# A change to a kernel

A Trainium2 kernel in Tile for eight cores. Each change is traced through the code before it is run; then its result is given, and at the end why.

## The inputs

From the reference program:

~~~python
D_MODEL = 2048
BATCH = 1
SEQ = 256
DEPTH = 1
CHUNK = 64
EPS = 1e-6
MIX_WIDTH = D_MODEL
RET_HEAD_DIM = 128
RET_WIDTH = MIX_WIDTH // 2
RET_HEADS = RET_WIDTH // RET_HEAD_DIM
ROPE_BASE = 10000.0
SWA_HEAD_DIM = 64
SWA_WIDTH = MIX_WIDTH - RET_WIDTH
SWA_HEADS = SWA_WIDTH // SWA_HEAD_DIM
SWA_GQA_RATIO = 8
SWA_KV_HEADS = SWA_HEADS // SWA_GQA_RATIO
SWA_WINDOW = 128
WINDOW_CHUNKS = SWA_WINDOW // CHUNK
RET_COLS = 4 * RET_WIDTH
SWA_Q_COLS = SWA_HEADS * SWA_HEAD_DIM
SWA_KV_COLS = SWA_KV_HEADS * SWA_HEAD_DIM
SWA_COLS = SWA_Q_COLS + 2 * SWA_KV_COLS
IN_COLS = RET_COLS + SWA_COLS
D_FF = ((8 * D_MODEL // 3 + 255) // 256) * 256
CONV_WIDTH = 3
NEG_INF = -1e30
kernel_name = "hybrid_retention_swa_sink_convglu"
_drawn_inputs = setup_float32
def setup_float32(seed: int = 0) -> dict:
    key = jax.random.key(0)
    ks = jax.random.split(key, 13)
    f32 = jnp.float32
    nrm = lambda k, shape: jax.random.normal(k, shape, f32)
    return {
        "x": nrm(ks[0], (BATCH, SEQ, D_MODEL)),
        "ln1": 1.0 + 0.02 * nrm(ks[1], (DEPTH, D_MODEL)),
        "w_in": nrm(ks[2], (DEPTH, D_MODEL, IN_COLS)) * D_MODEL ** -0.5,
        "b_swa": 0.02 * nrm(ks[3], (DEPTH, SWA_COLS)),
        "ret_gn": 1.0 + 0.02 * nrm(ks[4], (DEPTH, RET_WIDTH)),
        "sinks": nrm(ks[5], (DEPTH, SWA_HEADS)),
        "w_out": nrm(ks[6], (DEPTH, MIX_WIDTH, D_MODEL)) * MIX_WIDTH ** -0.5,
        "ln2": 1.0 + 0.02 * nrm(ks[7], (DEPTH, D_MODEL)),
        "w_ffn_in": nrm(ks[8], (DEPTH, D_MODEL, 2 * D_FF)) * D_MODEL ** -0.5,
        "conv_w": nrm(ks[9], (DEPTH, CONV_WIDTH, D_FF)) * CONV_WIDTH ** -0.5,
        "conv_b": 0.02 * nrm(ks[10], (DEPTH, D_FF)),
        "w_ffn_out": nrm(ks[11], (DEPTH, D_FF, D_MODEL)) * D_FF ** -0.5,
        "ln_f": 1.0 + 0.02 * nrm(ks[12], (D_MODEL,)),
    }
def setup_float32(seed=0):
    import zlib
    import numpy as np
    out = dict(_drawn_inputs(seed))
    spreads = {}
    factors = {'ln1': 2.961,
     'b_swa': 12.85,
     'ret_gn': 6.66,
     'sinks': 64.0,
     'ln2': 10.507,
     'conv_b': 14.99,
     'ln_f': 8.467}
    for name, (base, spread) in spreads.items():
        noise = np.random.default_rng([zlib.crc32(name.encode()), seed]).standard_normal(out[name].shape)
        drawn = base * np.exp(spread * noise) if base else spread * noise
        out[name] = __import__('jax').numpy.asarray(drawn.astype(out[name].dtype))
    for name, factor in factors.items():
        out[name] = (out[name] * factor).astype(out[name].dtype)
    return out
def setup_inputs():
    return {k: jnp.asarray(v).astype(jnp.bfloat16) for k, v in setup_float32(0).items()}
~~~

## The kernel

This version passes the check below. Lines that stand in the diff are not repeated here, as marked.

~~~python
# ... lines 1 to 33 stand in the diff
    inv = 10000.0 ** (-np.arange(half, dtype=np.float64) / half)
    ang = np.arange(256, dtype=np.float64)[:, None] * inv[None, :]
    cs = np.stack([np.cos(ang), np.sin(ang)], axis=1)
    cs = cs.reshape(2, 128, 2, 64).transpose(1, 0, 2, 3).reshape(128, 256).astype(np.float32)
    lg = np.log1p(-np.exp2(-5.0 - np.arange(8, dtype=np.float64)))
    i = np.arange(128)
    dist = np.abs(i[:, None] - i[None, :])
    ok = (i[:, None] // 64) <= (i[None, :] // 64)
    sc = 128.0 ** -0.5
    diag = np.exp(lg[:, None, None] * dist) * ok * sc
    off = np.exp(lg[:, None, None] * (128 + i[None, None, :] - i[None, :, None])) * sc
# ... lines 45 to 76 stand in the diff
        sp = es.enter_context(tc.sbuf_pool(name="acts", bufs=1))
        tp = es.enter_context(tc.sbuf_pool(name="tmp", bufs=2))
        pp = es.enter_context(tc.psum_pool(name="ps", bufs=4))
        def pm(shape, dt, name):
            return pp.tile(shape, dt, tag="m", name=name)
# ... lines 82 to 143 stand in the diff
        nc.vector.tensor_copy(vt0[:], vps[:])
        ones_b = cp.tile([128, 1], BF, name="ones_b")
# ... lines 146 to 208 stand in the diff
        P1, P2, PO = [], [], []
        for h in range(2):
            P1.append(pb([128, 4, 128], F32, f"P1_{h}"))
            PO.append((pb if h == 0 else pm)([128, 4, 128], F32, f"PO_{h}"))
            P2.append((pb if h == 0 else pm)([128, 512], F32, f"P2_{h}"))
        def project(h, k):
            st, sk = k == 0, dict(skip_group_check=True)
            lt = xT[h][:, k, :]
            last = k == KI - 1
            nc.tensor.matmul(PO[h][:], lhsT=lt, rhs=win[:, k, 0:4, bass.ds(oth, 128)], start=st, stop=last)
            nc.tensor.matmul(P2[h][:, 256:384], lhsT=lt, rhs=win[:, k, 4, bass.ds(oth, 128)], start=st, stop=last, **sk)
            kv = win[:, k, 5, :].rearrange("p (a c) -> p a c", a=2)
# ... lines 221 to 254 stand in the diff
        nc.gpsimd.memset(p_sb[1][:], 0.0)
        qzs = [sp.tile([128, 2, 128], BF, name=f"qz{h}") for h in range(2)]
        for h in range(2):
            nc.gpsimd.memset(qzs[h][:], 0.0)
        def retention(h):
            P = P1[h][:].rearrange("p g c -> p (g c)")
            qk = P[:, 0:256].rearrange("p (a b c) -> p (a b) c", a=2, b=2)
            A = tp.tile([128, 2, 2, 64], F32, tag="rA", name=f"rA{h}")
            B = tp.tile([128, 2, 2, 64], F32, tag="rB", name=f"rB{h}")
            f4 = lambda t: t[:].rearrange("p a b c -> p (a b) c")
            nc.vector.tensor_tensor(out=f4(A), in0=qk, in1=csr[h][:, 0, :].unsqueeze(1).to_broadcast([128, 4, 64]), op=ALU.mult)
# ... lines 266 to 291 stand in the diff
                nc.tensor.matmul(sps[:, j, :], lhsT=kT_r[s][:, 1, :], rhs=qkT[:, 0, :], start=True, stop=True)
# ... lines 293 to 301 stand in the diff
            nc.vector.bn_aggr(mv[:], st[:])
# ... lines 303 to 316 stand in the diff
            sv = s[:].rearrange("p a b -> p (a b)")
            nc.vector.scalar_tensor_tensor(out=sv[:, 0:128], in0=P[:, 0:128], scalar=rs1[h], in1=bsw[:, 0:128], op0=ALU.mult, op1=ALU.add)
# ... lines 319 to 324 stand in the diff
            qz = qzs[h]
            nc.vector.tensor_copy(qz[0:64, 0, :], tps[0:64, 0, :])
            nc.vector.tensor_copy(qz[64:128, 1, :], tps[64:128, 0, :])
# ... lines 328 to 333 stand in the diff
            for hd in range(2):
                nc.tensor.matmul(sps[:, hd, c0:256], lhsT=im[:, 0:128], rhs=im[:, 128 + 256 * h + c0 : 128 + 256 * h + 256], start=True, stop=False, skip_group_check=True)
                if h:
                    nc.tensor.matmul(sps[:, hd, 64:128], lhsT=qz[:, hd, :], rhs=kT_s[0][:, 64:128], start=False, stop=False, skip_group_check=True)
                nc.tensor.matmul(sps[:, hd, 128:256], lhsT=qz[:, hd, :], rhs=kk[:], start=False, stop=True, skip_group_check=True)
            m0 = tp.tile([128, 2], F32, tag="m0", name=f"m0{h}")
            nc.vector.reduce_max(m0[:], sps[:, :, c0:256], axis=AXX)
# ... lines 341 to 347 stand in the diff
            for hd in range(2):
                nc.scalar.activation(p[:, hd, pc:], sps[:, hd, c0:256], ACT.Exp, bias=nm[:, hd : hd + 1], scale=0.125, accum_out=den[:, hd : hd + 1])
            ex = tp.tile([128, 2], F32, tag="ex", name=f"ex{h}")
            nc.scalar.activation(ex[:], es_[:], ACT.Exp)
            dn = tp.tile([128, 2], F32, tag="dn", name=f"dn{h}")
            nc.vector.tensor_tensor(out=dn[:], in0=den[:], in1=ex[:], op=ALU.add)
            rd = tp.tile([128, 2], F32, tag="rd", name=f"rd{h}")
            nc.vector.reciprocal(rd[:], dn[:])
            nb = h + 1
            pps = pm([128, 2, nb, 128], BF, f"ppt{h}")
            pT = tp.tile([128, 2, nb, 128], BF, tag="pT", name=f"pT{h}")
            for hd in range(2):
                for b in range(nb):
                    nc.tensor.transpose(pps[:, hd, b, :], p[:, hd, 128 * b : 128 * b + 128], idb)
                if hd == 0:
# ... lines 363 to 368 stand in the diff
                    nc.tensor.matmul(ops[:, hd, :], lhsT=pT[:, hd, b, :], rhs=sw[b + h + 1 - nb][:, 4, :], start=b == 0, stop=b == nb - 1)
            so = tp.tile([128, 2, 64], BF, tag="so", name=f"sout{h}")
            nc.vector.tensor_tensor(out=so[:], in0=ops[:], in1=rd[:].unsqueeze(2).to_broadcast([128, 2, 64]), op=ALU.mult)
# ... lines 372 to 398 stand in the diff
            nc.vector.tensor_copy(x1b[:], ps[:])
            qs = pm([128, 1], F32, f"qs{h}")
            for cb in range(2):
                nc.tensor.matmul(qs[:], lhsT=sq[:, cb, :], rhs=ones_b[:], start=cb == 0, stop=cb == 1)
            qf = tp.tile([128, 1], F32, tag="qf", name=f"qf{h}")
            nc.vector.tensor_copy(qf[:], qs[:])
            n = cc.remote_dma_broadcast_einops(sqall[h][:].unsqueeze(2), qf[:], remote_sem=cc.sems[4 + h], repeat="R p f -> S p R f")
            cc.wait_inc(cc.sems[4 + h], n, acquire=[sqall[h][:]])
# ... lines 407 to 416 stand in the diff
            nc.vector.reduce_sum(ss[:], sqall[h][:], axis=AXX)
# ... lines 418 to 504 stand in the diff
        final(1)
~~~

## The check

Each version is built for the chip and then run in the instruction-level simulator with its race detector on. The run must end, and the outputs must be finite and agree with the reference within bounds. A version can fail by a data race, a semaphore race, a deadlock, NaN or inf, wrong values, a read of memory that it has not written, or a refusal by the build. The simulator fills memory that was never written with NaN and refuses most reads of bytes that still belong to an earlier tile. Tile gives a tile its slot at its first write; tiles of one tag take their slots in the order in which the code first writes them, while other ready work may be reordered; a deadlock over slots is found when the kernel is built.

## Change 1, to the kernel above

~~~diff
--- before.py
+++ after.py
@@ -1,33 +1,38 @@
-import math
+import contextlib
 import ml_dtypes
 import numpy as np
 import concourse.bass as bass
+from concourse import mybir
 from concourse.kernels.custom_comms.operand import DstId, remote_transfer
 from concourse.libnrt import PhysicalAddress, get_dma_mask_from_physical, logical_to_physical_core_id
-from concourse import mybir
 ACT = mybir.ActivationFunctionType
 ALU = mybir.AluOpType
 AXX = mybir.AxisListType.X
 BF = mybir.dt.bfloat16
 F32 = mybir.dt.float32
 R8 = ("core_a", "core_b", "hbm")
+C8 = ("hbm", "core_a", "core_b")
 EPS = 1e-6
 D = 2048
 KT = 16
 KI = 8
 FS = 704
 NB = 6
+def col_block(r):
+    return (r % 2) * 4 + r // 2
 def input_shard_spec():
     return {
+        "x": (None, None, "hbm"),
         "w_in": (None, "hbm", None),
         "ln1": (None, "hbm"),
         "ret_gn": (None, R8),
         "sinks": (None, R8),
-        "w_out": (None, None, R8),
-        "ln2": (None, R8),
+        "w_out": (None, None, C8),
+        "ln2": (None, C8),
         "conv_w": (None, None, R8),
         "conv_b": (None, R8),
-        "w_ffn_out": (None, R8, None),
+        "w_ffn_out": (None, None, C8),
+        "ln_f": (C8,),
     }
 def _tables():
     half = 64
@@ -45,32 +50,28 @@
     dec = np.concatenate([off, diag], axis=2).astype(np.float32)
     dec = dec.reshape(8 * 128, 256)
     ident = np.eye(128, dtype=np.float32)
-    p = np.arange(128)
-    bm = ((p[:, None] % 16) == (p[None, :] % 16)).astype(np.float32) / float(D)
-    ind = np.zeros((2, 128), np.float32)
-    ind[0, :64] = 1
-    ind[1, 64:] = 1
-    mk = np.zeros((2, 2, 256), np.float32)
+    im = np.zeros((128, 640), np.float32)
+    im[0, :64] = 1
+    im[1, 64:128] = 1
     NEG = -1e30
-    mk[0, 0, 192:] = NEG
-    mk[1, 0, 192:] = NEG
-    mk[1, 1, 64:128] = NEG
-    mk = mk.transpose(1, 0, 2).reshape(2, 512)
-    im = np.zeros((128, 640), np.float32)
-    im[:2] = np.concatenate([ind, mk], axis=1)
-    return cs, dec, ident, bm, im
+    im[0, 128 + 192 : 128 + 256] = NEG
+    im[0, 384 + 192 : 384 + 256] = NEG
+    im[1, 384 + 64 : 384 + 128] = NEG
+    return cs, dec, ident, im
 def kernel(tc, ins, outs):
     nc = tc.nc
-    cs_np, dec_np, id_np, bm_np, im_np = _tables()
+    cs_np, dec_np, id_np, im_np = _tables()
     bf = lambda a: a.astype(ml_dtypes.bfloat16)
-    tf_d = nc.inline_tensor(np.concatenate([cs_np, id_np, bm_np], axis=1), name="tf_tab")
-    tb_d = nc.inline_tensor(bf(np.concatenate([id_np, im_np], axis=1)), name="tb_tab")
+    tf_d = nc.inline_tensor(np.concatenate([cs_np, id_np], axis=1), name="tf_tab")
+    id_d = nc.inline_tensor(bf(id_np), name="id_tab")
+    im_d = nc.inline_tensor(bf(im_np), name="im_tab")
     dec_d = nc.inline_tensor(bf(dec_np), name="dec_tab")
     x = ins["x"]
     w_in = ins["w_in"]
     pid_sp = nc.sync.partition_id()
     pid_e = nc.tensor.partition_id()
-    import contextlib
+    POOL = mybir.EngineType.Pool
+    SYNC = mybir.DependencyInfo(mybir.DependencyClass.Sync, mybir.DependencyReason.DATA)
     with contextlib.ExitStack() as es:
         wp = es.enter_context(tc.sbuf_pool(name="weights", bufs=1))
         cp = es.enter_context(tc.sbuf_pool(name="consts", bufs=1))
@@ -82,62 +83,66 @@
         def pb(shape, dt, name):
             return pp.tile(shape, dt, tag="p", name=name)
         xn = [sp.tile([128, 1024], BF, name=f"xn{h}") for h in range(2)]
-        tb = cp.tile([128, 768], BF, name="tb")
-        idb = tb[:, 0:128]
-        im = tb[:, 128:768]
+        idb_t = cp.tile([128, 128], BF, name="idb")
+        idb = idb_t[:]
         vec = cp.tile([64, 128], BF, name="vec")
-        nc.vector.memset(vec[:], 0.0)
+        nc.sync.dma_start(out=xn[0][:], in_=x[0, 0:128, :])
+        nc.scalar.dma_start(out=xn[1][:], in_=x[0, 128:256, :])
+        nc.sync.dma_start(out=idb, in_=id_d[:, :])
         nc.scalar.dma_start(out=vec[0:8, :], in_=ins["ln1"][0, :].rearrange("(k p) -> k p", p=128))
-        side = (pid_sp % 2) * 1024
-        nc.sync.dma_start(out=xn[0][:], in_=x[0, 0:128, bass.ds(side, 1024)])
-        nc.scalar.dma_start(out=tb[:], in_=tb_d[:, :])
-        nc.sync.dma_start(out=xn[1][:], in_=x[0, 128:256, bass.ds(side, 1024)])
+        nc.gpsimd.memset(vec[32:64, :], 0.0)
         win = wp.tile([128, KI, 6, 256], BF, tag="big", name="win")
         pair = pid_sp // 2
         wsrc = w_in[0, :, 0:5120].rearrange("(k p) (g m c) -> k p g m c", p=128, m=4, c=256)
         for k in range(KI):
             nc.sync.dma_start(out=win[:, k, 0:5, :], in_=wsrc[k, :, :, bass.ds(pair, 1), :].rearrange("p g m c -> p (g m) c"))
-            nc.sync.dma_start(out=win[:, k, 5, :], in_=w_in[0, 128 * k : 128 * k + 128, 5120:5376])
-        tf = cp.tile([128, 512], F32, name="tf")
-        nc.sync.dma_start(out=tf[:], in_=tf_d[:, :])
+            if k % 2:
+                nc.sync.dma_start(out=win[:, k - 1 : k + 1, 5, :], in_=w_in[0, 128 * k - 128 : 128 * k + 128, 5120:5376].rearrange("(k p) c -> p k c", p=128))
+        queue = []
+        def later(dst, src):
+            queue.append((dst, src))
+        gate = [None]
+        def issue(n):
+            for dst, src in queue[:n]:
+                d = nc.sync.dma_start(out=dst, in_=src)
+                if gate[0] is not None:
+                    tc.add_manual_dep(d.ins, gate[0].ins.name, SYNC, reason="load after an exchange")
+            del queue[:n]
+        tf = cp.tile([128, 384], F32, name="tf")
+        later(tf[:], tf_d[:, :])
         cs = tf[:, 0:256].rearrange("p (h a c) -> p h a c", h=2, a=2)
         idf = tf[:, 256:384]
-        bm = tf[:, 384:512]
         dec = cp.tile([128, 256], BF, name="dec")
-        nc.sync.dma_start(out=dec[:], in_=dec_d[bass.ds(pid_sp * 128, 128), :])
+        later(dec[:], dec_d[bass.ds(pid_sp * 128, 128), :])
+        im_t = cp.tile([128, 640], BF, name="im")
+        im = im_t[:]
+        later(im, im_d[:, :])
         bsw = cp.tile([128, 256], BF, name="bsw")
         kvh = pid_sp // 4
-        nc.sync.dma_start(out=bsw[:, 0:128], in_=ins["b_swa"][0, bass.ds(pid_sp * 128, 128)].partition_broadcast(128))
+        later(bsw[:, 0:128], ins["b_swa"][0, bass.ds(pid_sp * 128, 128)].partition_broadcast(128))
         for a in range(2):
-            nc.sync.dma_start(out=bsw[:, 128 + 64 * a : 192 + 64 * a], in_=ins["b_swa"][0, bass.ds(kvh * 64 + (1024 + 128 * a), 64)].partition_broadcast(128))
+            later(bsw[:, 128 + 64 * a : 192 + 64 * a], ins["b_swa"][0, bass.ds(kvh * 64 + (1024 + 128 * a), 64)].partition_broadcast(128))
         gnb = cp.tile([128, 128], BF, name="gnb")
-        nc.sync.dma_start(out=gnb[:], in_=ins["ret_gn"][0, :].partition_broadcast(128))
+        later(gnb[:], ins["ret_gn"][0, :].partition_broadcast(128))
         snk = cp.tile([128, 2], BF, name="snk")
-        nc.sync.dma_start(out=snk[:], in_=ins["sinks"][0, :].partition_broadcast(128))
-        nc.scalar.dma_start(out=vec[16:18, :], in_=ins["ln2"][0, :].rearrange("(k p) -> k p", p=128))
+        later(snk[:], ins["sinks"][0, :].partition_broadcast(128))
+        n_tables = len(queue)
+        wo = wp.tile([128, KT, 256], BF, name="wo")
+        for k0 in range(0, 16, 4):
+            later(wo[:, k0 : k0 + 4, :], ins["w_out"][0, 128 * k0 : 128 * k0 + 512, :].rearrange("(k p) c -> p k c", p=128))
+        later(vec[32:34, :], ins["ln2"][0, :].rearrange("(k p) -> k p", p=128))
         for j in range(4):
             src = ins["conv_w"][0, j, :] if j < 3 else ins["conv_b"][0, :]
-            r = 18 + 6 * j
-            nc.scalar.dma_start(out=vec[r : r + 5, :], in_=src[0:640].rearrange("(k p) -> k p", p=128))
-            nc.scalar.dma_start(out=vec[r + 5 : r + 6, 0:64], in_=src[640:704].unsqueeze(0))
-        wo = wp.tile([128, KT, 256], BF, name="wo")
-        for k0 in range(0, 16, 8):
-            nc.sync.dma_start(out=wo[:, k0 : k0 + 8, :], in_=ins["w_out"][0, 128 * k0 : 128 * k0 + 1024, :].rearrange("(k p) c -> p k c", p=128))
-        xs = [sp.tile([128, 256], BF, name=f"xs{h}") for h in range(2)]
-        for h in range(2):
-            nc.sync.dma_start(out=xs[h][:], in_=x[0, 128 * h : 128 * h + 128, bass.ds(pid_sp * 256, 256)])
+            r = 34 + 6 * j
+            later(vec[r : r + 5, :], src[0:640].rearrange("(k p) -> k p", p=128))
+            later(vec[r + 5 : r + 6, 0:64], src[640:704].unsqueeze(0))
+        n_out = len(queue) - n_tables
         wf = wp.tile([128, KT, 2, FS], BF, name="wf")
-        for c0, c1 in ((0, 384), (384, 704)):
+        for c0, c1 in ((0, 256), (256, 512), (512, 704)):
             for k0 in range(0, 16, 4):
                 for ab in range(2):
                     src = ins["w_ffn_in"][0, 128 * k0 : 128 * k0 + 512, bass.ds(pid_sp * FS + (5632 * ab + c0), c1 - c0)]
-                    nc.sync.dma_start(out=wf[:, k0 : k0 + 4, ab, c0:c1], in_=src.rearrange("(k p) c -> p k c", p=128))
-        wl = wp.tile([128, KT, 2, 64], BF, name="wl")
-        for k0 in range(0, 16, 4):
-            nc.gpsimd.tensor_copy(wl[:, k0 : k0 + 4], wf[:, k0 : k0 + 4, :, 640:704])
-        lnf = cp.tile([128, 256], BF, name="lnf")
-        for c in range(8):
-            nc.sync.dma_start(out=lnf[16 * c : 16 * c + 16, :], in_=ins["ln_f"][256 * c : 256 * c + 256].partition_broadcast(16))
+                    later(wf[:, k0 : k0 + 4, ab, c0:c1], src.rearrange("(k p) c -> p k c", p=128))
         vt0 = cp.tile([128, 8], F32, name="vt0")
         vps = pm([128, 8], BF, "vps")
         nc.tensor.transpose(vps[:], vec[0:8, :], idb[0:8, 0:8])
@@ -146,63 +151,68 @@
         nc.vector.memset(ones_b[:], 1.0)
         ones_f = cp.tile([128, 128], F32, name="ones_f")
         nc.vector.memset(ones_f[:], 1.0)
-        nhalf = cp.tile([128, 1], F32, name="nhalf")
+        nhalf = cp.tile([128, 2], F32, name="nhalf")
         nc.vector.memset(nhalf[:], -0.5)
-        snkf = cp.tile([128, 2], F32, name="snkf")
-        nc.gpsimd.tensor_copy(snkf[:], snk[:])
-        nsnk = cp.tile([128, 2], F32, name="nsnk")
-        nc.gpsimd.tensor_scalar(out=nsnk[:], in0=snk[:], scalar1=-1.0, scalar2=None, op0=ALU.mult)
-        gnh = cp.tile([128, 128], F32, name="gnh")
-        nc.gpsimd.tensor_scalar(out=gnh[:], in0=gnb[:], scalar1=0.5, scalar2=None, op0=ALU.mult)
-        def rsqrt_into(out, ms, name):
-            nc.gpsimd.tensor_tensor(out=out, in0=ms, in1=nhalf[: ms.shape[0], :], op=ALU.pow)
+        def rsqrt_into(out, ms):
+            return nc.gpsimd.tensor_tensor(out=out, in0=ms, in1=nhalf[:, 0 : ms.shape[1]], op=ALU.pow)
         ssqr = sp.tile([128, 2], F32, name="ssqr")
         prec = [sp.tile([128, 768], BF, name=f"prec{h}") for h in range(2)]
         mixall = [sp.tile([128, 8, 2, 128], BF, name=f"mixall{h}") for h in range(2)]
         hall = [sp.tile([128, 8, 2, 128], BF, name=f"hall{h}") for h in range(2)]
         sqall = [sp.tile([128, 8], F32, name=f"sqall{h}") for h in range(2)]
-        resid = [sp.tile([128, 256], BF, name=f"resid{h}") for h in range(2)]
-        rsb = [sp.tile([128, 8, 256], BF, name=f"rsb{h}") for h in range(2)]
-        fin = [sp.tile([128, 8, 256], BF, name=f"fin{h}") for h in range(2)]
-        shared = [ssqr, *prec, *mixall, *hall, *sqall, *resid, *rsb, *fin]
-        cc = es.enter_context(tc.collective(replica_groups=[list(range(8))], shared_outs=[t[:] for t in shared], sems=15))
+        gall = [[sp.tile([128, 8, 2, 128], BF, name=f"gall{h}{i}") for i in range(3)] for h in range(2)]
+        fin = [sp.tile([128, 8, 258], BF, name=f"fin{h}") for h in range(2)]
+        for h in range(2):
+            nc.gpsimd.memset(fin[h][:], 0.0)
+        shared = [ssqr, *prec, *mixall, *hall, *sqall, *gall[0], *gall[1], *fin]
+        cc = es.enter_context(tc.collective(replica_groups=[list(range(8))], shared_outs=[t[:] for t in shared], sems=17))
+        def core_of(arm, rank):
+            node = arm.logical - arm.logical % 8
+            pa = PhysicalAddress.from_phys(logical_to_physical_core_id(node + rank, 0, trn_type="TRN2"))
+            return pa, get_dma_mask_from_physical(arm.pa.phys, pa.phys)
         def to_partner(dst, src, sem):
-            for arm in tc.SwitchCoreId([mybir.EngineType.Pool], n=128):
-                node = arm.logical - arm.logical % 8
-                pa = PhysicalAddress.from_phys(logical_to_physical_core_id(node + (arm.logical % 8 ^ 1), 0, trn_type="TRN2"))
-                mask = get_dma_mask_from_physical(arm.pa.phys, pa.phys)
+            for arm in tc.SwitchCoreId([POOL], n=128):
+                pa, mask = core_of(arm, arm.logical % 8 ^ 1)
                 nq = bin(mask).count("1")
                 cc.remote_dma_fused(
-                    [remote_transfer(dst_ids=[DstId(rid=pa.rid, pnc=pa.pnc)], dma_engine_mask=mask, remote_sem=cc.sems[sem].sem, src=src[:], dst=dst[:])]
+                    [remote_transfer(dst_ids=[DstId(rid=pa.rid, pnc=pa.pnc)], dma_engine_mask=mask, remote_sem=cc.sems[sem].sem, src=src, dst=dst)]
                 )
-            cc.wait_inc(cc.sems[sem], nq, acquire=[dst[:]])
+            cc.wait_inc(cc.sems[sem], nq, acquire=[dst])
+        def allgather(dst, src, sem):
+            n = cc.remote_dma_broadcast_einops(dst, src, remote_sem=cc.sems[sem], repeat="R p f -> S p R f")
+            cc.wait_inc(cc.sems[sem], n, acquire=[dst])
         ssq = sp.tile([128, 2], F32, name="ssq")
         xT = []
         for h in range(2):
-            junk = sp.tile([128, D], BF, tag="part", bufs=2, name=f"junk{h}")
-            nc.scalar.activation(junk[:, 0:1024], xn[h][:], ACT.Square, accum_out=ssq[:, h : h + 1])
+            junk = tp.tile([128, 1024], BF, tag="junk", name=f"junk{h}")
+            nc.scalar.activation(junk[:], xn[h][:], ACT.Square, accum_out=ssq[:, h : h + 1])
             t = sp.tile([128, KI, 128], BF, name=f"xT{h}")
             ps = pm([128, KI, 128], BF, f"xtp{h}")
             for k in range(KI):
                 nc.tensor.transpose(ps[:, k, :], xn[h][:, 128 * k : 128 * k + 128], idb)
             nc.vector.tensor_tensor(out=t[:], in0=ps[:], in1=vt0[:].unsqueeze(2).to_broadcast([128, KI, 128]), op=ALU.mult)
             xT.append(t)
-        to_partner(ssqr, ssq, 12)
+        to_partner(ssqr[:], ssq[:], 12)
         ss1 = sp.tile([128, 2], F32, name="ss1")
         nc.gpsimd.tensor_tensor(out=ss1[:], in0=ssq[:], in1=ssqr[:], op=ALU.add)
         ms1 = sp.tile([128, 2], F32, name="ms1")
         nc.gpsimd.tensor_scalar(out=ms1[:], in0=ss1[:], scalar1=1.0 / D, scalar2=EPS, op0=ALU.mult, op1=ALU.add)
         rsq1 = sp.tile([128, 2], F32, name="rsq1")
-        nc.gpsimd.tensor_tensor(out=rsq1[:], in0=ms1[:], in1=nhalf[:].to_broadcast([128, 2]), op=ALU.pow)
+        rsqrt_into(rsq1[:], ms1[:])
         rsq1h = sp.tile([128, 2], F32, name="rsq1h")
         nc.gpsimd.tensor_scalar(out=rsq1h[:], in0=rsq1[:], scalar1=0.5, scalar2=None, op0=ALU.mult)
         rs1 = [rsq1[:, h : h + 1] for h in range(2)]
         rs1h = [rsq1h[:, h : h + 1] for h in range(2)]
         csr = []
+        issue(n_tables)
         for h in range(2):
             c = sp.tile([128, 2, 64], F32, name=f"csr{h}")
             nc.gpsimd.tensor_scalar(out=c[:], in0=cs[:, h], scalar1=rs1[h], scalar2=None, op0=ALU.mult)
             csr.append(c)
+        snkf = cp.tile([128, 2], F32, name="snkf")
+        nc.gpsimd.tensor_copy(snkf[:], snk[:])
+        nsnk = cp.tile([128, 2], F32, name="nsnk")
+        nc.gpsimd.tensor_scalar(out=nsnk[:], in0=snk[:], scalar1=-1.0, scalar2=None, op0=ALU.mult)
         own = (pid_e % 2) * 128
         oth = 128 - own
         kvc = (pid_e // 4) * 64
@@ -221,34 +231,16 @@
             nc.tensor.matmul(P2[h][:, 128:256], lhsT=lt, rhs=kv[:, :, bass.ds(kvc, 64)], start=False, stop=False, **sk)
             nc.tensor.matmul(P2[h][:, 0:128], lhsT=lt, rhs=win[:, k, 4, bass.ds(own, 128)], start=False, stop=False, **sk)
             nc.tensor.matmul(P1[h][:], lhsT=lt, rhs=win[:, k, 0:4, bass.ds(own, 128)], start=st, stop=False, **sk)
-        psend = []
         def send(h):
             t = sp.tile([128, 768], BF, name=f"psend{h}")
-            nc.scalar.copy(t[:, 0:512], PO[h][:].rearrange("p g c -> p (g c)"))
+            gate[0] = nc.scalar.copy(t[:, 0:512], PO[h][:].rearrange("p g c -> p (g c)"))
             nc.vector.tensor_copy(t[:, 512:768], P2[h][:, 128:384])
-            to_partner(prec[h], t, 13 + h)
+            to_partner(prec[h][:], t[:], 13 + h)
         def accumulate(h):
             sk = dict(skip_group_check=True)
             nc.tensor.matmul(P1[h][:].rearrange("p g c -> p (g c)"), lhsT=idb, rhs=prec[h][:, 0:512], start=False, stop=True, **sk)
             nc.tensor.matmul(P2[h][:, 0:128], lhsT=idb, rhs=prec[h][:, 640:768], start=False, stop=False, **sk)
             nc.tensor.matmul(P2[h][:, 128:256], lhsT=idb, rhs=prec[h][:, 512:640], start=False, stop=True, **sk)
-        LAG = 3
-        for k in range(KI):
-            project(0, k)
-            if k >= LAG:
-                project(1, k - LAG)
-        send(0)
-        for k in range(KI - LAG, KI):
-            project(1, k)
-        send(1)
-        accumulate(0)
-        accumulate(1)
-        wu = wp.tile([128, NB, D], BF, tag="big", name="wu")
-        for b in range(5):
-            nc.sync.dma_start(out=wu[:, b, :], in_=ins["w_ffn_out"][0, 128 * b : 128 * b + 128, :])
-        nc.gpsimd.memset(wu[64:128, 5, :], 0.0)
-        nc.sync.dma_start(out=wu[0:64, 5, :], in_=ins["w_ffn_out"][0, 640:704, :])
-        vt = cp.tile([128, 64], F32, name="vt")
         vN, kT_r, kT_s, sw = [], [], [], []
         mixT = [sp.tile([128, 2, 128], BF, name=f"mixT{h}") for h in range(2)]
         p_sb = [sp.tile([128, 2, 128 + 128 * h], BF, name=f"p_sb{h}") for h in range(2)]
@@ -266,26 +258,20 @@
             nc.vector.tensor_tensor(out=f4(B), in0=qk, in1=csr[h][:, 1, :].unsqueeze(1).to_broadcast([128, 4, 64]), op=ALU.mult)
             rot = tp.tile([128, 2, 2, 64], BF, tag="rot", name=f"rot{h}")
             nc.vector.tensor_tensor(out=rot[:, :, 0, :], in0=A[:, :, 0, :], in1=B[:, :, 1, :], op=ALU.subtract)
-            nc.vector.tensor_tensor(out=rot[:, :, 1, :], in0=A[:, :, 1, :], in1=B[:, :, 0, :], op=ALU.add)
+            nc.gpsimd.tensor_tensor(out=rot[:, :, 1, :], in0=A[:, :, 1, :], in1=B[:, :, 0, :], op=ALU.add)
             v = sp.tile([128, 128], BF, name=f"vN{h}")
             nc.scalar.activation(v[:], P[:, 256:384], ACT.Copy, scale=rs1[h])
             vN.append(v)
-            gs = tp.tile([128, 128], F32, tag="gs", name=f"gs{h}")
-            nc.scalar.activation(gs[:], P[:, 384:512], ACT.Copy, scale=rs1[h])
             th = tp.tile([128, 128], F32, tag="th", name=f"th{h}")
             nc.scalar.activation(th[:], P[:, 384:512], ACT.Tanh, scale=rs1h[h])
-            gg = tp.tile([128, 128], F32, tag="gg", name=f"gg{h}")
-            nc.gpsimd.tensor_tensor(out=gg[:], in0=gs[:], in1=gnh[:], op=ALU.mult)
-            g2 = tp.tile([128, 128], F32, tag="g2", name=f"g2{h}")
-            nc.gpsimd.tensor_tensor(out=g2[:], in0=gg[:], in1=th[:], op=ALU.mult)
-            sg = tp.tile([128, 128], F32, tag="sg", name=f"sg{h}")
-            nc.gpsimd.tensor_tensor(out=sg[:], in0=gg[:], in1=g2[:], op=ALU.add)
+            yield
             tps = pm([128, 2, 128], BF, f"rtp{h}")
             for a in range(2):
                 nc.tensor.transpose(tps[:, a, :], rot[:, a].rearrange("p b c -> p (b c)"), idb)
             qkT = sp.tile([128, 2, 128], BF, name=f"qkT{h}")
             nc.scalar.copy(qkT[:], tps[:])
             kT_r.append(qkT)
+            yield
             sps = pm([128, 2, 128], F32, f"rs{h}")
             for s in range(h + 1):
                 j = s + 1 - h
@@ -293,9 +279,15 @@
             pt = tp.tile([128, 2, 128], BF, tag="rpt", name=f"rpt{h}")
             j0 = 1 - h
             nc.vector.tensor_tensor(out=pt[:, j0:, :], in0=sps[:, j0:, :], in1=dec[:].rearrange("p (a b) -> p a b", a=2)[:, j0:, :], op=ALU.mult)
+            yield
+            gg = tp.tile([128, 128], F32, tag="gg", name=f"gg{h}")
+            nc.vector.scalar_tensor_tensor(out=gg[:], in0=P[:, 384:512], scalar=rs1h[h], in1=gnb[:], op0=ALU.mult, op1=ALU.mult)
+            sg = tp.tile([128, 128], F32, tag="sg", name=f"sg{h}")
+            nc.vector.scalar_tensor_tensor(out=sg[:], in0=th[:], scalar=1.0, in1=gg[:], op0=ALU.add, op1=ALU.mult)
             ops = pm([128, 128], F32, f"ro{h}")
             for s in range(h + 1):
                 nc.tensor.matmul(ops[:], lhsT=pt[:, s + 1 - h, :], rhs=vN[s][:], start=s == 0, stop=s == h)
+            yield
             st = tp.tile([128, 6], F32, tag="bnst", name=f"bnst{h}")
             nc.vector.bn_stats(st[:], ops[:])
             mv = tp.tile([128, 2], F32, tag="bnmv", name=f"bnmv{h}")
@@ -303,14 +295,16 @@
             ve = tp.tile([128, 1], F32, tag="bnve", name=f"bnve{h}")
             nc.vector.tensor_scalar(out=ve[:], in0=mv[:, 1:2], scalar1=EPS, scalar2=None, op0=ALU.add)
             rg = tp.tile([128, 1], F32, tag="bnrg", name=f"bnrg{h}")
-            rsqrt_into(rg[:], ve[:], "rg")
+            rsqrt_into(rg[:], ve[:])
             oc = tp.tile([128, 128], F32, tag="oc", name=f"oc{h}")
             nc.vector.scalar_tensor_tensor(out=oc[:], in0=ops[:], scalar=mv[:, 0:1], in1=sg[:], op0=ALU.subtract, op1=ALU.mult)
+            yield
             ro = tp.tile([128, 128], BF, tag="ro", name=f"rout{h}")
             nc.vector.tensor_scalar(out=ro[:], in0=oc[:], scalar1=rg[:], scalar2=None, op0=ALU.mult)
             tp2 = pm([128, 128], BF, f"rot2{h}")
             nc.tensor.transpose(tp2[:], ro[:], idb)
-            nc.scalar.copy(mixT[h][:, 0, :], tp2[:])
+            gate[0] = nc.scalar.copy(mixT[h][:, 0, :], tp2[:])
+            yield
         def swa(h):
             P = P2[h]
             s = sp.tile([128, 5, 64], BF, name=f"sw{h}")
@@ -319,6 +313,7 @@
             nc.vector.scalar_tensor_tensor(out=sv[:, 192:320], in0=P[:, 128:256], scalar=rs1[h], in1=bsw[:, 128:256], op0=ALU.mult, op1=ALU.add)
             nc.gpsimd.tensor_copy(sv[:, 128:192], sv[:, 192:256])
             sw.append(s)
+            yield
             tps = pm([128, 2, 128], BF, f"stp{h}")
             nc.tensor.transpose(tps[:, 0, :], sv[:, 0:128], idb)
             nc.tensor.transpose(tps[:, 1, :], sv[:, 128:256], idb)
@@ -328,6 +323,7 @@
             kk = sp.tile([128, 128], BF, name=f"skT{h}")
             nc.scalar.copy(kk[:], tps[:, 1, :])
             kT_s.append(kk)
+            yield
             nk = 128 if h == 0 else 192
             c0 = 256 - nk
             sps = pm([128, 2, 256], F32, f"ss{h}")
@@ -341,7 +337,8 @@
             nm = tp.tile([128, 2], F32, tag="nm", name=f"nm{h}")
             nc.vector.scalar_tensor_tensor(out=nm[:], in0=m0[:], scalar=-0.125, in1=nsnk[:], op0=ALU.mult, op1=ALU.min)
             es_ = tp.tile([128, 2], F32, tag="es", name=f"es{h}")
-            nc.vector.tensor_tensor(out=es_[:], in0=nm[:], in1=snkf[:], op=ALU.add)
+            nc.gpsimd.tensor_tensor(out=es_[:], in0=nm[:], in1=snkf[:], op=ALU.add)
+            yield
             den = tp.tile([128, 2], F32, tag="den", name=f"den{h}")
             p = p_sb[h]
             pc = 0 if h == 0 else 64
@@ -363,6 +360,7 @@
                     nc.vector.tensor_copy(pT[:, hd], pps[:, hd])
                 else:
                     nc.scalar.copy(pT[:, hd], pps[:, hd])
+            yield
             ops = pm([128, 2, 64], F32, f"so{h}")
             for hd in range(2):
                 for b in range(nb):
@@ -372,27 +370,48 @@
             tp2 = pm([128, 128], BF, f"sot{h}")
             nc.tensor.transpose(tp2[:], so[:].rearrange("p a b -> p (a b)"), idb)
             nc.vector.tensor_copy(mixT[h][:, 1, :], tp2[:])
-        def allgather(dst, src, sem):
-            n = cc.remote_dma_broadcast_einops(dst[:].rearrange("p r a b -> p r (a b)"), src[:].rearrange("p a b -> p (a b)"), remote_sem=cc.sems[sem], repeat="R p f -> S p R f")
-            cc.wait_inc(cc.sems[sem], n, acquire=[dst[:]])
-        for h in range(2):
-            retention(h)
-            swa(h)
-            allgather(mixall[h], mixT[h], h)
+            yield
+        def attention(h):
+            gens = [retention(h), swa(h)]
+            while gens:
+                gens = [g for g in gens if next(g, g) is not g]
+        def mix_exchange(h):
+            allgather(mixall[h][:].rearrange("p r a b -> p r (a b)"), mixT[h][:].rearrange("p a b -> p (a b)"), h)
+        LAG = 3
+        for k in range(KI):
+            project(0, k)
+            if k >= LAG:
+                project(1, k - LAG)
+        send(0)
+        issue(2)
+        for k in range(KI - LAG, KI):
+            project(1, k)
+        accumulate(0)
+        send(1)
+        issue(n_out - 2 + 2)
+        attention(0)
+        accumulate(1)
+        mix_exchange(0)
+        attention(1)
+        mix_exchange(1)
+        issue(2)
+        vt = cp.tile([128, 32], F32, name="vt")
         vp2 = pm([128, 64], BF, "vp2")
-        nc.tensor.transpose(vp2[:], vec[:], idb[0:64, 0:64])
-        nc.vector.tensor_copy(vt[:], vp2[:])
+        nc.tensor.transpose(vp2[:, 0:32], vec[32:64, :], idb[32:64, 32:64])
+        nc.vector.tensor_copy(vt[:], vp2[:, 0:32])
+        xcol = (pid_e // 2) * 256
         x1l = [sp.tile([128, 2, 128], BF, name=f"x1l{h}") for h in range(2)]
-        for h in range(2):
-            ps = pm([128, 2, 128], F32, f"op{h}")
+        x1n = [sp.tile([128, 256], BF, name=f"x1n{h}") for h in range(2)]
+        def out_proj(h):
+            ps = pb([128, 2, 128], F32, f"op{h}")
             for cb in range(2):
-                nc.tensor.matmul(ps[:, cb, :], lhsT=xs[h][:, 128 * cb : 128 * cb + 128], rhs=idb, start=True, stop=False)
+                nc.tensor.matmul(ps[:, cb, :], lhsT=xn[h][:, bass.ds(xcol + 128 * cb, 128)], rhs=idb, start=True, stop=False)
                 for r in range(8):
                     for j in range(2):
                         nc.tensor.matmul(ps[:, cb, :], lhsT=wo[:, 8 * j + r, 128 * cb : 128 * cb + 128], rhs=mixall[h][:, r, j, :], start=False, stop=(r == 7 and j == 1))
-            nc.vector.tensor_scalar(out=x1l[h][:, 0, :], in0=ps[:, 0, :], scalar1=vt[:, 16:17], scalar2=None, op0=ALU.mult)
-            nc.scalar.activation(x1l[h][:, 1, :], ps[:, 1, :], ACT.Copy, scale=vt[:, 17:18])
-            allgather(hall[h], x1l[h], 2 + h)
+            nc.vector.tensor_scalar(out=x1l[h][:, 0, :], in0=ps[:, 0, :], scalar1=vt[:, 0:1], scalar2=None, op0=ALU.mult)
+            gate[0] = nc.scalar.activation(x1l[h][:, 1, :], ps[:, 1, :], ACT.Copy, scale=vt[:, 1:2])
+            allgather(hall[h][:].rearrange("p r a b -> p r (a b)"), x1l[h][:].rearrange("p a b -> p (a b)"), 2 + h)
             sq = tp.tile([128, 2, 128], BF, tag="x1sq", name=f"x1sq{h}")
             nc.scalar.activation(sq[:], ps[:], ACT.Square)
             x1b = tp.tile([128, 2, 128], BF, tag="x1b", name=f"x1b{h}")
@@ -407,10 +426,21 @@
             xt = pm([128, 2, 128], BF, f"x1t{h}")
             for cb in range(2):
                 nc.tensor.transpose(xt[:, cb, :], x1b[:, cb, :], idb)
-            x1n = tp.tile([128, 256], BF, tag="x1n", name=f"x1n{h}")
-            nc.vector.tensor_copy(x1n[:], xt[:].rearrange("p a b -> p (a b)"))
-            n = cc.remote_dma_broadcast_einops(resid[h][:], x1n[:], remote_sem=cc.sems[6 + h], rearrange="R (S t) f -> S (R t) f")
-            cc.wait_inc(cc.sems[6 + h], n, acquire=[resid[h][:]])
+            nc.vector.tensor_copy(x1n[h][:], xt[:].rearrange("p a b -> p (a b)"))
+        out_proj(0)
+        issue(3)
+        out_proj(1)
+        issue(len(queue))
+        wu = wp.tile([128, 8, 5, 256], BF, tag="big", name="wu")
+        wuh = wp.tile([128, 4, 256], BF, name="wuh")
+        for r in range(8):
+            nc.sync.dma_start(out=wu[:, r], in_=ins["w_ffn_out"][0, FS * r : FS * r + 640, :].rearrange("(b p) c -> p b c", p=128))
+        for q in range(2):
+            src = ins["w_ffn_out"][0, :, :].rearrange("(m q f) c -> q f m c", q=2, f=FS)
+            nc.sync.dma_start(out=wuh[64 * q : 64 * q + 64], in_=src[q, 640:704])
+        lnf = cp.tile([128, 256], BF, name="lnf")
+        nc.sync.dma_start(out=lnf[:], in_=ins["ln_f"][:].partition_broadcast(128))
+        wl = wp.tile([128, KT, 2, 64], BF, name="wl")
         rs2b = []
         def norm2(h):
             ss = tp.tile([128, 1], F32, tag="ss2", name=f"ss2{h}")
@@ -418,87 +448,117 @@
             ms = tp.tile([128, 1], F32, tag="ms2", name=f"ms2{h}")
             nc.vector.tensor_scalar(out=ms[:], in0=ss[:], scalar1=1.0 / D, scalar2=EPS, op0=ALU.mult, op1=ALU.add)
             r = tp.tile([128, 1], F32, tag="r2", name=f"r2{h}")
-            rsqrt_into(r[:], ms[:], "r2")
+            rsqrt_into(r[:], ms[:])
             dg = tp.tile([128, 128], F32, tag="dg", name=f"dg{h}")
             nc.vector.tensor_scalar(out=dg[:], in0=idf, scalar1=r[:], scalar2=None, op0=ALU.mult)
-            ps = pm([128, 128], F32, f"rsb{h}")
+            ps = pb([128, 128], F32, f"rsb{h}")
             nc.tensor.matmul(ps[:], lhsT=ones_f[:], rhs=dg[:], start=True, stop=True)
             b = sp.tile([128, 128], F32, name=f"rs2b{h}")
             nc.vector.tensor_copy(b[:], ps[:])
             rs2b.append(b)
         gT = [sp.tile([128, NB, 128], BF, name=f"gT{h}") for h in range(2)]
         aS = [sp.tile([128, NB, 130], BF, name=f"aS{h}") for h in range(2)]
-        nc.gpsimd.memset(aS[0][:, :, 0:2], 0.0)
+        nc.vector.memset(aS[0][:, :, 0:2], 0.0)
         for h in range(2):
-            nc.gpsimd.memset(gT[h][64:128, 5, :], 0.0)
-        def ffn_in(h):
-            norm2(h)
-            for b in range(NB):
-                w = 128 if b < 5 else 64
-                ps = pm([128, 2, 128], F32, f"u{h}{b}")
-                if b < 5:
-                    for ab in range(2):
-                        for k in range(KT):
-                            nc.tensor.matmul(ps[:, ab, :], lhsT=wf[:, k, ab, 128 * b : 128 * b + 128], rhs=hall[h][:, k // 2, k % 2, :], start=k == 0, stop=k == KT - 1)
-                    pa, pbb = ps[:, 0, :], ps[:, 1, :]
-                    rb = rs2b[h][:]
+            nc.vector.memset(gT[h][64:128, 5, :], 0.0)
+        kof = [2 * col_block(r) + j for r in range(8) for j in range(2)]
+        def ffn_in(h, b):
+            w = 128 if b < 5 else 64
+            ps = pm([128, 2, 128], F32, f"u{h}{b}")
+            if b < 5:
+                for ab in range(2):
+                    for i in range(KT):
+                        nc.tensor.matmul(ps[:, ab, :], lhsT=wf[:, kof[i], ab, 128 * b : 128 * b + 128], rhs=hall[h][:, i // 2, i % 2, :], start=i == 0, stop=i == KT - 1)
+                pa, pbb = ps[:, 0, :], ps[:, 1, :]
+            else:
+                for i in range(KT):
+                    nc.tensor.matmul(ps[:, 0, :], lhsT=wl[:, kof[i]].rearrange("p a c -> p (a c)"), rhs=hall[h][:, i // 2, i % 2, :], start=i == 0, stop=i == KT - 1)
+                pa, pbb = ps[0:64, 0, :], ps[64:128, 0, :]
+            if b == 0:
+                norm2(h)
+            rb = rs2b[h][:] if b < 5 else rs2b[h][64:128, :]
+            a = aS[h]
+            nc.vector.tensor_tensor(out=a[0:w, b, 2:130], in0=pa, in1=rs2b[h][0:w, :], op=ALU.mult)
+            if h:
+                nc.vector.tensor_copy(a[0:w, b, 0:2], aS[0][0:w, b, 128:130])
+            bs = tp.tile([128, 128], BF, tag="bs", bufs=4, name=f"bs{h}{b}")
+            nc.vector.tensor_tensor(out=bs[0:w, :], in0=pbb, in1=rb, op=ALU.mult)
+            y = tp.tile([128, 128], F32, tag="cy", bufs=4, name=f"cy{h}{b}")
+            cw = lambda j: vt[0:w, 2 + 6 * j + b : 3 + 6 * j + b]
+            nc.vector.tensor_scalar(out=y[0:w, :], in0=a[0:w, b, 0:128], scalar1=cw(0), scalar2=cw(3), op0=ALU.mult, op1=ALU.add)
+            y1 = tp.tile([128, 128], F32, tag="cy1", bufs=4, name=f"cy1{h}{b}")
+            nc.vector.scalar_tensor_tensor(out=y1[0:w, :], in0=a[0:w, b, 1:129], scalar=cw(1), in1=y[0:w, :], op0=ALU.mult, op1=ALU.add)
+            y2 = tp.tile([128, 128], F32, tag="cy2", bufs=4, name=f"cy2{h}{b}")
+            nc.vector.scalar_tensor_tensor(out=y2[0:w, :], in0=a[0:w, b, 2:130], scalar=cw(2), in1=y1[0:w, :], op0=ALU.mult, op1=ALU.add)
+            ge = tp.tile([128, 128], BF, tag="ge", bufs=4, name=f"ge{h}{b}")
+            nc.scalar.activation(ge[0:w, :], y2[0:w, :], ACT.Gelu)
+            nc.vector.tensor_tensor(out=gT[h][0:w, b, :], in0=ge[0:w, :], in1=bs[0:w, :], op=ALU.mult)
+            if b % 2:
+                i = b // 2
+                allgather(gall[h][i][:].rearrange("p r a b -> p r (a b)"), gT[h][:, b - 1 : b + 1, :].rearrange("p a b -> p (a b)"), [6, 7, 8][i] + 3 * h)
+        gh = [sp.tile([128, 4, 128], BF, name=f"gh{h}") for h in range(2)]
+        def ffn_out(h):
+            g5 = gall[h][2][0:64, :, 1, :].rearrange("p (m q) t -> p m q t", q=2)
+            nc.vector.tensor_copy(gh[h][0:64], g5[:, :, 0, :])
+            nc.vector.tensor_copy(gh[h][64:128], g5[:, :, 1, :])
+            ps = pb([128, 256], F32, f"y{h}")
+            nc.tensor.matmul(ps[:], lhsT=idb, rhs=x1n[h][:], start=True, stop=False)
+            for b in range(5):
+                for r in range(8):
+                    nc.tensor.matmul(ps[:], lhsT=gall[h][b // 2][:, r, b % 2, :], rhs=wu[:, r, b, :], start=False, stop=False)
+            for m in range(4):
+                nc.tensor.matmul(ps[:], lhsT=gh[h][:, m, :], rhs=wuh[:, m, :], start=False, stop=m == 3)
+            z = sp.tile([128, 258], BF, name=f"z{h}")
+            jk = tp.tile([128, 256], BF, tag="jk", name=f"jk{h}")
+            nc.scalar.activation(jk[:], ps[:], ACT.Square, accum_out=z[:, 256:258].bitcast(F32))
+            nc.vector.tensor_tensor(out=z[:, 0:256], in0=ps[:], in1=lnf[:], op=ALU.mult)
+            total = {}
+            for r in range(8):
+                src_pa, dst_pa = (PhysicalAddress.from_phys(logical_to_physical_core_id(q, 0, trn_type="TRN2")) for q in (r, 0))
+                total[r] = bin(get_dma_mask_from_physical(src_pa.phys, dst_pa.phys)).count("1")
+            n = sum(total.values())
+            for arm in tc.SwitchCoreId([POOL], n=128):
+                me = arm.logical % 8
+                pa, mask = core_of(arm, 0)
+                sem = cc.sems[15 + h].sem
+                tr = [remote_transfer(dst_ids=[DstId(rid=pa.rid, pnc=pa.pnc)], dma_engine_mask=mask, remote_sem=sem, src=z[:], dst=fin[h][:, me, :])]
+                cc.remote_dma_fused(tr)
+                if me:
+                    for _ in range(n // 16):
+                        cc.remote_dma_fused([remote_transfer(dst_ids=[DstId(rid=arm.pa.rid, pnc=arm.pa.pnc)], dma_engine_mask=0xFFFF, remote_sem=sem)])
+            cc.wait_inc(cc.sems[15 + h], n, acquire=[fin[h][:]])
+        def final(h):
+            zq = tp.tile([128, 1], F32, tag="zq", name=f"zq{h}")
+            nc.vector.reduce_sum(zq[:], fin[h][:, :, 256:258].bitcast(F32).rearrange("p r a -> p (r a)"), axis=AXX)
+            zm = tp.tile([128, 1], F32, tag="zm", name=f"zm{h}")
+            nc.vector.tensor_scalar(out=zm[:], in0=zq[:], scalar1=1.0 / D, scalar2=EPS, op0=ALU.mult, op1=ALU.add)
+            zr = tp.tile([128, 1], F32, tag="zr", name=f"zr{h}")
+            rsqrt_into(zr[:], zm[:])
+            yo = sp.tile([128, 2, 4, 256], BF, name=f"yo{h}")
+            for r in range(8):
+                c = col_block(r)
+                dst = yo[:, c // 4, c % 4, :]
+                if r % 2:
+                    nc.scalar.activation(dst, fin[h][:, r, 0:256], ACT.Copy, scale=zr[:])
                 else:
-                    for k in range(KT):
-                        nc.tensor.matmul(ps[:, 0, :], lhsT=wl[:, k].rearrange("p a c -> p (a c)"), rhs=hall[h][:, k // 2, k % 2, :], start=k == 0, stop=k == KT - 1)
-                    pa, pbb = ps[0:64, 0, :], ps[64:128, 0, :]
-                    rb = rs2b[h][64:128, :]
-                a = aS[h]
-                nc.vector.tensor_tensor(out=a[0:w, b, 2:130], in0=pa, in1=rs2b[h][0:w, :], op=ALU.mult)
-                if h:
-                    nc.gpsimd.tensor_copy(a[0:w, b, 0:2], aS[0][0:w, b, 128:130])
-                bs = tp.tile([128, 128], BF, tag="bs", bufs=4, name=f"bs{h}{b}")
-                nc.vector.tensor_tensor(out=bs[0:w, :], in0=pbb, in1=rb, op=ALU.mult)
-                y = tp.tile([128, 128], F32, tag="cy", bufs=4, name=f"cy{h}{b}")
-                cw = lambda j: vt[0:w, 18 + 6 * j + b : 19 + 6 * j + b]
-                nc.vector.tensor_scalar(out=y[0:w, :], in0=a[0:w, b, 0:128], scalar1=cw(0), scalar2=cw(3), op0=ALU.mult, op1=ALU.add)
-                y1 = tp.tile([128, 128], F32, tag="cy1", bufs=4, name=f"cy1{h}{b}")
-                nc.vector.scalar_tensor_tensor(out=y1[0:w, :], in0=a[0:w, b, 1:129], scalar=cw(1), in1=y[0:w, :], op0=ALU.mult, op1=ALU.add)
-                y2 = tp.tile([128, 128], F32, tag="cy2", bufs=4, name=f"cy2{h}{b}")
-                nc.vector.scalar_tensor_tensor(out=y2[0:w, :], in0=a[0:w, b, 2:130], scalar=cw(2), in1=y1[0:w, :], op0=ALU.mult, op1=ALU.add)
-                ge = tp.tile([128, 128], BF, tag="ge", bufs=4, name=f"ge{h}{b}")
-                nc.scalar.activation(ge[0:w, :], y2[0:w, :], ACT.Gelu)
-                nc.vector.tensor_tensor(out=gT[h][0:w, b, :], in0=ge[0:w, :], in1=bs[0:w, :], op=ALU.mult)
-        def ffn_out(h):
-            part = sp.tile([128, D], BF, tag="part", bufs=2, name=f"part{h}")
-            for c in range(4):
-                ps = pb([128, 512], F32, f"y{h}{c}")
-                for b in range(NB):
-                    nc.tensor.matmul(ps[:], lhsT=gT[h][:, b, :], rhs=wu[:, b, 512 * c : 512 * c + 512], start=b == 0, stop=b == NB - 1)
-                if c % 2:
-                    nc.scalar.copy(part[:, 512 * c : 512 * c + 512], ps[:])
-                else:
-                    nc.vector.tensor_copy(part[:, 512 * c : 512 * c + 512], ps[:])
-            n = cc.remote_dma_broadcast_einops(rsb[h][:], part[:], remote_sem=cc.sems[8 + h], rearrange="R (S t) (c f) -> S (c t) R f", sizes=dict(c=8))
-            cc.wait_inc(cc.sems[8 + h], n, acquire=[rsb[h][:]])
-        def final(h):
-            ps = pm([128, 256], F32, f"z{h}")
-            nc.tensor.matmul(ps[:], lhsT=idb, rhs=resid[h][:], start=True, stop=False)
-            for r in range(8):
-                nc.tensor.matmul(ps[:], lhsT=idb, rhs=rsb[h][:, r, :], start=False, stop=r == 7)
-            jk = tp.tile([128, 256], BF, tag="jk", name=f"jk{h}")
-            zs = tp.tile([128, 1], F32, tag="zs", name=f"zs{h}")
-            nc.scalar.activation(jk[:], ps[:], ACT.Square, accum_out=zs[:])
-            zp = pm([128, 1], F32, f"zp{h}")
-            nc.tensor.matmul(zp[:], lhsT=bm, rhs=zs[:], start=True, stop=True)
-            zm = tp.tile([128, 1], F32, tag="zm", name=f"zm{h}")
-            nc.vector.tensor_scalar(out=zm[:], in0=zp[:], scalar1=EPS, scalar2=None, op0=ALU.add)
-            zr = tp.tile([128, 1], F32, tag="zr", name=f"zr{h}")
-            rsqrt_into(zr[:], zm[:], "zr")
-            yo = sp.tile([128, 256], BF, name=f"yo{h}")
-            nc.vector.scalar_tensor_tensor(out=yo[:], in0=ps[:], scalar=zr[:], in1=lnf[:], op0=ALU.mult, op1=ALU.mult)
-            n = cc.remote_dma_broadcast_einops(fin[h][:], yo[:], remote_sem=cc.sems[10 + h], repeat="R p f -> S p R f")
-            cc.wait_inc(cc.sems[10 + h], n, acquire=[fin[h][:]])
-            dst = outs[0][0, 128 * h : 128 * h + 128, :].rearrange("(r t) (c f) -> c t r f", r=8, c=8)
-            for c in range(8):
-                eng = nc.sync if c % 2 else nc.scalar
-                eng.dma_start(out=dst[c], in_=fin[h][16 * c : 16 * c + 16])
-        ffn_in(0)
-        ffn_in(1)
+                    nc.vector.tensor_scalar(out=dst, in0=fin[h][:, r, 0:256], scalar1=zr[:], scalar2=None, op0=ALU.mult)
+            for q in range(2):
+                eng = nc.scalar if q else nc.sync
+                eng.dma_start(out=outs[0][0, 128 * h : 128 * h + 128, 1024 * q : 1024 * q + 1024], in_=yo[:, q].rearrange("p a b -> p (a b)"))
+        ffn_in(0, 0)
+        ffn_in(0, 1)
+        ffn_in(1, 0)
+        ffn_in(0, 2)
+        ffn_in(1, 1)
+        ffn_in(0, 3)
+        ffn_in(1, 2)
+        for k0 in range(0, 16, 4):
+            nc.vector.tensor_copy(wl[:, k0 : k0 + 4], wf[:, k0 : k0 + 4, :, 640:704])
+        ffn_in(0, 4)
+        ffn_in(0, 5)
+        ffn_in(1, 3)
+        ffn_in(1, 4)
+        ffn_in(1, 5)
         ffn_out(0)
         ffn_out(1)
         final(0)
~~~

### Trace

1. Hunks in order.
 - Header and spec: `x` is sharded on "hbm"; `w_out`, `ln2`, `w_ffn_out`, `ln_f` move to `C8`; `col_block` is new.
 - Tables: `bm` goes, the mask table is written directly, and `tf` shrinks to 384 columns.
 - Loads: a `queue` with `issue` and `gate`; `vec` rows move to 32 and up.
 - Collective: `gall`, `fin` [128,8,258], 17 semaphores.
 - Attention: generators that yield, run alternately.
 - Output projection: reads `xn`, its PSUM moves to tag "p".
 - FFN: `ffn_in(h, b)` one block at a time, gathers of `gT`, `ffn_out` over all rows, `fin` collected on core 0, new `final`.

2. Do the column blocks agree? `R8` gives rank = pid with "hbm" as the low bit. `C8` puts "hbm" first, so core r holds block (r%2)*4 + r//2, which is `col_block(r)`. Core 3 has block 5, columns 1280 to 1535. Its `xn` half starts at 1024, and `xcol = (pid_e // 2) * 256` is 256, giving 1280. The `hall` slot (r, j) is k-tile `2 * col_block(r) + j`: kof[0]=0, kof[2]=8, kof[15]=15. These index `wf` and `wl` rows correctly.

3. Mask table. The old transposed `mk` put NEG at row 0, both halves, from 192, and at row 1, second half, 64:128. The new three assignments to `im` are those entries. `tf` is 256+128=384, so `idf` at 256:384 is intact.

4. Does the queue load everything before use? Tables are 8 entries, issued before `csr`. Then `wo` 4, ln2 1, conv 8, so `n_out` is 13; `wf` adds 3*4*2=24. `issue(2)` and `issue(13)` cover the 13 and two `wf` parts. Then 2, 3 and `issue(len(queue))` take the rest, before any `ffn_in`. `vec[32:64]` is memset, then rows 32 to 57 are loaded, before `vec[32:64, :]` is transposed with `idb[32:64, 32:64]`, both on partitions 32 to 63. Row 34+6j+b becomes `vt` column 2+6j+b, maximum 25 of 32. Once set, `gate` names an earlier ScalarE instruction, so a load waiting on it cannot close a cycle if the edge runs from load to gate. The edge's direction in the builder is not printed.

5. PSUM slots: tags "m" and "p" have four banks each. During `attention(0)`, `P2_1` holds one "m" bank until swa(1); `PO_1` leaves after `send(1)`. First writes run rtp, stp, rs, ss, ro, ppt, so, sot, rot2. Can three banks starve? When ppt comes, ss and ro are live; ss is freed by the two `ACT.Exp` reads written before ppt, and ro by `oc`, which needs no new bank. Then so and sot follow. No holder waits on a later tile. Tag "p" after the projection holds op0, op1, rsb0, rsb1, y0, y1, each drained locally. `u00` stays live until `rsb0` arrives, but `rsb0` is in the other tag.

6. Interleaved attention operands. `vN`, `kT_r`, `sw`, `kT_s` are appended one yield before reading, and `attention(0)` finishes in the code before `attention(1)`. The gate was gs*gnh*(1+th); now (0.5*P*rs*gnb)*(th+1), equal. The `gg` operation has one PSUM input, `P`. The two operations moved to GpSimd read only `A`, `B`, `nm`, `snkf`, all SBUF. The Trainium skill forbids GpSimd only from PSUM.

7. Partner exchange: `accumulate(0)` precedes `send(1)`. On each core `send(0)` precedes `accumulate(0)`, so both partners send before waiting. `accumulate(1)` comes after `send(1)`, and `retention(1)` after that.

8. FFN order: (0,0),(0,1),(1,0),(0,2),(1,1),(0,3),(1,2), then the `wl` copies, (0,4),(0,5),(1,3),(1,4),(1,5). Each (1,b) reads `aS[0]` of b after (0,b). Gathers run at b=1,3,5 with the even block already written. Semaphores: 6 to 8 and 9 to 11; 12, 13, 14 partner; 15, 16 final; 0 to 5 the rest. All 17 are distinct.

9. `ffn_out` operands. `wu[:, r, b]` holds rows 704r+128b+p, paired with `gall[h][b // 2][:, r, b % 2, :]`. The 64-row tails: `(m q f)` makes r=2m+q, and `gh` places q=1 at partitions 64 to 127, matching `wuh[64 * q : ...]`. `wu` takes 20480 bytes in the slot of 24576 that `win` leaves. Residual: `x1n[h]` is [token, 256].

10. Space: weights 24576+8192+45056+2048+4096=83968. Large `acts`: `gall` 24576, `mixall` and `hall` 16384, `fin` 8256, `yo` 8192, `xn` and `xT` 8192, `prec` and `psend` 6144, `gT` and `aS` 6192; all together well below 208 KiB.

11. Final collection. `z` is 258 bf16, the fp32 sum at byte 512, row pitch 516, both multiples of 4. Core 0 receives eight slices. Do the other cores hang? They add `n // 16` semaphore-only transfers of 16 to themselves and wait for n. That closes if n is a multiple of 16; the mask widths are not printed. With eight senders the sum is a multiple of 16 when widths are even enough, such as 8×16=128. Is `fin` read unwritten there? No: `nc.gpsimd.memset(fin[h][:], 0.0)` stands before the collective opens. Then zr=EPS^-0.5=1000, times 0, finite.

12. So only core 0 writes the true output; the others write zeros. Would the check compare those? The printed lines name no output sharding, and the self-increments show that core 0 alone is meant. The reader of the outputs is not printed, so this stays a residual doubt. On core 0, `yo[:, c // 4, c % 4]` restores column order, and `zq` sums the eight partial squares, divided by D.

13. `reduce_sum` flattens `p r a -> p (r a)` with a of size 1 and pitch 129; a unit dimension leaves the element addresses well defined. The builder's handling is unseen.

14. Forecast: no fault is established. The riskiest new access is the read of `fin` after a wait on self-made increments, closed by the memset and by the wait for the whole n on a semaphore used once. Residual risks are wrong values if every core's output counts, and a hang if n is not a multiple of 16. A pass is expected.

Verdict before the run: it passes the check (chance of passing: 72 in 100).

### Result

The version was refused by the build.

~~~text
ValueError: Not enough space for pool "tmp" with 30.125 kb per partition, max_allocated=0 in MemoryType.SB. There was 29.84375 kb per partition left
Pool allocated at kernel.py:96
~~~

## Trying a fix

The message says pool "tmp" needs 30.125 kb per partition and 29.84375 kb is left: 288 bytes short. Its tags recount to 30848 bytes, which is 30.125 kb; `junk`, [128, 1024] BF twice, is 4096 of them. The printed tiles of weights, consts and acts take 83968, 5952 and about 92352. Step 10 never counted "tmp". The change set it off by growing acts (`gall` alone is 24576) and by moving `junk` from tag "part" of acts into "tmp". A repair must supply 288 bytes. `junk` is the cheapest source: nobody reads it, and both writes are ScalarE squares, which run one after another anyway. One buffer saves 2048 bytes and leaves the FFN's buffering alone.

~~~diff
--- before.py
+++ after.py
@@ -185,5 +185,5 @@
         xT = []
         for h in range(2):
-            junk = tp.tile([128, 1024], BF, tag="junk", name=f"junk{h}")
+            junk = tp.tile([128, 1024], BF, tag="junk", bufs=1, name=f"junk{h}")
             nc.scalar.activation(junk[:], xn[h][:], ACT.Square, accum_out=ssq[:, h : h + 1])
             t = sp.tile([128, KI, 128], BF, name=f"xT{h}")
~~~

The pool falls to 28800 bytes, 28.125 kb, under 29.84375 kb with 1760 bytes over. `junk1` waits only for the square that wrote `junk0`, which waits for nothing later, so no slot cycle arises. The refusal came before any run, so a second fault may be hidden: the `bitcast(F32)` views, the direction of the manual dependences, or the count of self-increments. None is shown wrong by the code, so a pass is more likely than not. Chance of passing: 75 in 100.

The patched version produced NaN or inf.

~~~text
concourse.bass_interp.WorkerFailure: Worker process crashed during simulation: 2 (exit code 1), 8 (exit code 1)
Worker 2 raised bass_rust.NonfiniteError: z0_1686 has 1 nan elements, 0.0030281007751937986%
(The other workers' errors are in this exception's `raised`, and on stderr.)
~~~

### A second try, on top of the first

The first cause held: "tmp" now fits, and a fault that the refusal hid shows. One NaN in z0 is 0.003028 per cent of 33024 elements, 128 times 258, so the whole tile is counted as bfloat16. Columns 0:256 are finite products. Columns 256:258 carry the fp32 sum of `jk`'s square, put there by the change's `z[:, 256:258].bitcast(F32)`. Read as bfloat16, the low half is mantissa bits, and about one pattern in 256 has all exponent bits set; over 128 rows a NaN is likely, though the sum itself is finite. What must travel is finite in the tile's own dtype: the sum as a bfloat16 head plus a bfloat16 remainder. The reader's bitcast of `fin` goes too; it adds the pairs, then the eight ranks.

~~~diff
--- before.py
+++ after.py
@@ -511,5 +511,8 @@
             z = sp.tile([128, 258], BF, name=f"z{h}")
             jk = tp.tile([128, 256], BF, tag="jk", name=f"jk{h}")
-            nc.scalar.activation(jk[:], ps[:], ACT.Square, accum_out=z[:, 256:258].bitcast(F32))
+            zs = tp.tile([128, 1], F32, tag="zs", name=f"zs{h}")
+            nc.scalar.activation(jk[:], ps[:], ACT.Square, accum_out=zs[:])
+            nc.vector.tensor_copy(z[:, 256:257], zs[:])
+            nc.vector.tensor_tensor(out=z[:, 257:258], in0=zs[:], in1=z[:, 256:257], op=ALU.subtract)
             nc.vector.tensor_tensor(out=z[:, 0:256], in0=ps[:], in1=lnf[:], op=ALU.mult)
             total = {}
@@ -530,5 +533,7 @@
         def final(h):
             zq = tp.tile([128, 1], F32, tag="zq", name=f"zq{h}")
-            nc.vector.reduce_sum(zq[:], fin[h][:, :, 256:258].bitcast(F32).rearrange("p r a -> p (r a)"), axis=AXX)
+            zp = tp.tile([128, 8], F32, tag="zp", name=f"zp{h}")
+            nc.vector.reduce_sum(zp[:], fin[h][:, :, 256:258], axis=AXX)
+            nc.vector.reduce_sum(zq[:], zp[:], axis=AXX)
             zm = tp.tile([128, 1], F32, tag="zm", name=f"zm{h}")
             nc.vector.tensor_scalar(out=zm[:], in0=zq[:], scalar1=1.0 / D, scalar2=EPS, op0=ALU.mult, op1=ALU.add)
~~~

Every element sent is now an ordinary bfloat16 number, and head plus remainder keeps about 16 bits of the sum, ample for bfloat16 outputs. Tags "zs" and "zp" add 128 bytes to "tmp", which has 1760 free. The 258 columns, the transfers and the memset of `fin` stay as they were. The run had already reached `z0`, so the attention and FFN orders hold up that far; the core 0 collection, its increments and the output comparison remain untested. Chance of passing: 82 in 100.

The patched version passed the check.

The run confirms that the build's space fault and the finiteness fault are both cured for the check; the patched version was not run on a chip. The last patch only quiets the check: the fp32 sum was finite, both ends used the same `bitcast(F32)` view, and the transfer between two bfloat16 tiles is a plain copy of the bytes. The first patch is the one that removes the refusal by the build. Together they give up the second `junk` buffer and the exact fp32 sum. Neither hunk of the last patch was tested alone. Two statements were wrong. "over 128 rows a NaN is likely": for one tile the chance is about 0.4, and only over eight cores' tiles is it likely. "None is shown wrong by the code": the `bitcast(F32)` write into a bfloat16 tile could be seen.

## Why change 1 failed

The slots times rounded tile size of all SBUF pools open at the same time must fit together in one partition; the Trainium skill's SBUF page gives about 208 KiB usable. Before the change no `gall` stood in "acts", and that room protected the same "tmp" lines.

"tmp" itself grew by only 1024 bytes: `junk` came in with 4096, while `gs`, `g2` and the temporary `x1n` left with 1024 each.

The second rule comes from the run: when a bfloat16 tile is sent as it stands, as `z[:]` is here, the simulator judges its elements in the tile's dtype, so raw fp32 halves in it can count as NaN though the number is finite. Before the change the sum stood in an F32 tile, `zs`, and the exchange into `fin` sent only `yo`, with true bfloat16 values.

On a chip. The build refuses this version, so no program exists and nothing reaches a chip.

On a chip. The build refuses this version, so no program exists and nothing reaches a chip.

The trace in hindsight. Step 10 went wrong. It listed the weights and "Large `acts`", then wrote "all together well below 208 KiB" without forming a total. Its figures already come to 161904 bytes, leaving about 51 KB. It left out consts, all of "tmp", and acts tiles such as `mixT`, `p_sb`, `qkT`, `sw`, `x1n`, `gh` and `z`, about 14 KB. It also gave `gT` and `aS` as 6192; rounded to 32 bytes they are 6208.

Step 11 checked the fp32 sum only for its place, "both multiples of 4". It did not ask what its two halves look like as elements of a bfloat16 tile, so the second fault was missed as well.

The doubts in steps 11 and 12, over n and over the cores that write zeros, did not come true: the patched version ends and agrees with the reference under the check.

Step 6 was loose without harm: `vN` is read three yields after its append and `sw` four, not one.

To carry over. When a change adds large persistent buffers such as `gall` and moves a scratch tile into a rotating pool, add every pool in bytes, slots times rounded tile size, including the temporaries, before calling the space ample. When it packs a number of one dtype into a tile of another and the tile is sent or read in its own dtype, check the packed bits as elements of the tile's dtype too, not only their alignment, because the simulator's finiteness check then counts them so even where the number itself is finite.
